# A change to a kernel

A Trainium2 kernel in raw Bass. Each change is traced through the code before it is run; then its result is given, and at the end why.

## The inputs

From the reference program:

~~~python
D_MODEL = 1024
BATCH = 1
SEQ = 256
DEPTH = 1
POOL_WINDOWS = (2, 4, 8, 16)
POOL_WIDTH = D_MODEL // 2
POOL_GROUP = POOL_WIDTH // len(POOL_WINDOWS)
HEAD_DIM = 64
N_HEADS = (D_MODEL // 2) // HEAD_DIM
N_KV_HEADS = 2
ATTN_WIDTH = N_HEADS * HEAD_DIM
KV_WIDTH = N_KV_HEADS * HEAD_DIM
WINDOW = 128
BLOCK = 128
ROPE_THETA = 500000.0
ROT_DIM = HEAD_DIM // 4
MIX_WIDTH = POOL_WIDTH + ATTN_WIDTH
IN_WIDTH = POOL_WIDTH + ATTN_WIDTH + 2 * KV_WIDTH
D_FF = 2816
EPS = 1e-6
NEG_INF = -1e30
CHUNK = 64
Q_BLOCK = 128
N_MEM = 256
SSD_HEADS = 16
SSD_HEAD_DIM = 64
SSD_D_INNER = SSD_HEADS * SSD_HEAD_DIM
SSD_GROUPS = 4
SSD_STATE = 128
SSD_CONV = 4
SSD_XBC = SSD_D_INNER + 2 * SSD_GROUPS * SSD_STATE
MLA_HEADS = 16
MLA_Q_RANK = 384
MLA_KV_RANK = 256
MLA_NOPE = 64
MLA_ROPE = 32
MLA_V = 64
ROPE_THETA_2 = 10000.0
MIX_WIDTH_2 = SSD_D_INNER + MLA_HEADS * MLA_V
IN_SSD = SSD_D_INNER + SSD_XBC + SSD_HEADS
IN_MLA = MLA_Q_RANK + MLA_KV_RANK + MLA_ROPE
MEM_HEADS = 4
def setup_inputs(seed=0):
    out = dict(first_inputs(seed))
    for name, value in second_inputs(seed + 1).items():
        if name != "x":
            out[name + "_2"] = value
    return out
def setup_inputs(seed=0):
    import zlib
    import numpy as np
    out = dict(_drawn_inputs(seed))
    spreads = {}
    factors = {'sinks': 5.391,
     'ffn2_post': 3.181,
     'norm_mix_w_2': 4.384,
     'ssd_conv_b_2': 8.0,
     'ssd_norm_w_2': 6.729,
     'mla_q_norm_w_2': 8.0,
     'mla_kv_norm_w_2': 8.0,
     'norm_memx_w_2': 8.0,
     'norm_mem_w_2': 8.0,
     'norm_ffn_w_2': 6.183,
     'ffn_conv_b_2': 26.319,
     'norm_final_w_2': 22.069,
     'ssd_d_2': 24.293}
    for name, (base, spread) in spreads.items():
        noise = np.random.default_rng([zlib.crc32(name.encode()), seed]).standard_normal(out[name].shape)
        drawn = base * np.exp(spread * noise) if base else spread * noise
        out[name] = __import__('jax').numpy.asarray(drawn.astype(out[name].dtype))
    for name, factor in factors.items():
        out[name] = (out[name] * factor).astype(out[name].dtype)
    return out
~~~

## The kernel

This version passes the check below. Parts that the changes do not touch are left out, as marked.

~~~python
from contextlib import ExitStack
import numpy as np
import concourse.bass as bass
from concourse import mybir
F32 = mybir.dt.float32
F32R = mybir.dt.float32r
BF16 = mybir.dt.bfloat16
I32 = mybir.dt.int32
ACT = mybir.ActivationFunctionType
ALU = mybir.AluOpType
AX = mybir.AxisListType
P = 128
TT = 2
# ... lines 14 to 25 left out
MH, NOPE, ROPE, MV = 16, 64, 32, 64
# ... lines 27 to 34 left out
NCH = DFF // FC
RING = 3
UW = 2048
# ... lines 38 to 44 left out
UNITS = _n
SPARE = {}
# ... lines 47 to 49 left out
HOME = {u: SPARE.get(u, (u - sum(v < u for v in SPARE)) % RING) for u in range(UNITS)}
HOME_BEFORE = {u: max((v for v in range(u) if HOME[v] == HOME[u]), default=None) for u in range(UNITS)}
# ... lines 52 to 54 left out
NIDX = {n: i for i, (n, _) in enumerate(NORMS)}
# ... lines 56 to 90 left out
def constants():
# ... lines 92 to 97 left out
    for g, w in enumerate(POOL_WINDOWS):
        m = ((t[:, None] <= t[None, :]) & (t[:, None] > t[None, :] - w)) / np.minimum(t + 1, w)[None, :]
        m = m - np.eye(S)
        at = C_BAND + g * 384
# ... lines 102 to 114 left out
def two_blocks(nc, a, consts, mla_rows, out):
    with ExitStack() as ctx:
        def sb(name, shape, dt=F32):
            return ctx.enter_context(nc.sbuf_tensor(name, shape, dt))
        def sem(name):
            return ctx.enter_context(nc.semaphore(name))
        raw = [sb(f"raw{i}", [P, UW]) for i in range(RING)]
        w_hi = [sb(f"w_hi{i}", [P, UW], F32R) for i in range(RING)]
        w_lo = [sb(f"w_lo{i}", [P, UW], F32R) for i in range(RING)]
# ... lines 124 to 127 left out
        hT_hi = sb("hT_hi", [P, 2, S], F32R)
        hT_lo = sb("hT_lo", [P, 2, S], F32R)
# ... lines 130 to 159 left out
        rec = sb("rec", [P, 2, TT, 4])
        conv_now = sb("conv_now", [P, 8, 2])
        k_rope = sb("k_rope", [P, TT, ROPE])
        sm = sb("sm", [P, 12, TT * SH])
        (mx3, neg3, sum3, rec3) = (sb(n, [P, MEMH * TT]) for n in ("mx3", "neg3", "sum3", "rec3"))
        with ExitStack() as under_arena:
            under_arena.enter_context(nc.sbuf_tensor("below_end_hT", [P, 4096], F32))
            end_hi = under_arena.enter_context(nc.sbuf_tensor("end_hi", [P, 2, S], F32R))
            end_lo = under_arena.enter_context(nc.sbuf_tensor("end_lo", [P, 2, S], F32R))
            under_arena.enter_context(nc.sbuf_tensor("below_spare", [P, 10592 - 4096 - 4 * S], F32))
            for i in range(2):
                w_hi.append(under_arena.enter_context(nc.sbuf_tensor(f"spare_hi{i}", [P, UW], F32R)))
                w_lo.append(under_arena.enter_context(nc.sbuf_tensor(f"spare_lo{i}", [P, UW], F32R)))
        arena = sb("arena", [P, 18784])
        def view(at, *dims):
            v = arena[:, at:at + int(np.prod(dims))]
            if len(dims) == 2:
                return v.rearrange("p (a b) -> p a b", a=dims[0])
            if len(dims) == 3:
                return v.rearrange("p (a b c) -> p a b c", a=dims[0], b=dims[1])
            return v
        rows = view(0, 4, P)
        act_in = view(0, TT, 512)
        u_s = view(0, 4, S)
        r_row = view(3072, S)
        diag = view(3328, TT, P)
        ones = view(3584, P)
        conv_y = view(1024, 4, S)
        silu_g = view(2048, 2, 256)
        act_s = view(2560, 2, 256)
        z1 = view(0, TT, 1280)
        qT1 = view(2560, 4, S)
        kT1 = view(3584, S)
        dT = view(3840, 4, S)
        pool_y = view(4864, TT, PW)
        o1 = view(5888, TT, PW)
        prob1 = [view(6912 + i * 512, 512) for i in range(2)]
        probT1 = [view(at, 512) for at in (7936, 9728)]
        w_pool_sb = view(8704, 4, P)
        pool_scale = view(9216, 512)
        zg = view(0, TT, D)
        tail = view(2048, TT, TAILW)
        xbcT = view(3424, 16, S)
        xbc_in = [view(7520 + i * 1024, TT, 512) for i in range(2)]
        xs_tok = view(7520, TT, D)
        conv_x = view(9568, 4, S)
        xdt = view(9568, TT, D)
        steps = view(11616, SH, P)
        decay = [view(13664 + i * 512, 4, P) for i in range(2)]
        cbm = view(14688, SG, 3 * P)
        y_ssd = view(16224, TT, D)
        qT2 = view(0, MH, S)
        rope_tmp = [view(7520 + 512 * i, TT, MH, ROT2 // 2) for i in range(4)]
        q_tok = view(4448, TT, MH, QK)
        o2T = view(7520, KT, S)
        k_tok = view(9568, TT, MH, QK)
        v_tok = view(12640, TT, MH * MV)
        kT2 = view(14688, MH, S)
        kT3 = view(4096, KT, S)
        v3 = view(6144, TT, D)
        qT3 = view(8192, KT, S)
        prob3 = [view(2048 + i * 512, 512) for i in range(2)]
        probT3 = [view(3072 + i * 512, 512) for i in range(2)]
        def prob(gi):
            return view(4448 + gi % 2 * 1536, 1536)
        def prob_T(gi):
            return view(9568 + gi % 2 * 1536, 1536)
        ps = ctx.enter_context(nc.psum_tensor("ps", [P, 8, 512], F32))
        dn = ps[:, 4:8, :].rearrange("p (t h) n -> p t (h n)", t=TT)
        y_banks = ps[:, 6:8, :].rearrange("p b n -> p (b n)")
        sums_of = lambda name: ssq_mla if name == "mla" else ssq
        factors_of = lambda name: rstd_mla if name == "mla" else rstd
        def banks(b, n):
            return ps[:, b:b + n, :].rearrange("p b n -> p (b n)")
        ident = cst[:, C_ID:C_ID + P]
        tri = cst[:, C_TRI:C_TRI + P]
        later = cst[:, C_GT:C_GT + P]
        ident_n = lambda n: cst[0:n, C_ID:C_ID + n]
        def bc(ap, n):
            return ap.unsqueeze(ap.ndim).broadcast_to(list(ap.shape) + [n])
# ... lines 240 to 246 stand in the diff
        (cols_ps, cols_ready, consts_bf, half_ready, exp_warm) = map(sem, (
            "cols_ps", "cols_ready", "consts_bf", "half_ready", "exp_warm"))
        (ang_ready, trig_ready) = map(sem, ("ang_ready", "trig_ready"))
        (ssq_done, rstd_done, scaled, xt_ps, xt_hi, xt_lo) = map(sem, (
            "ssq_done", "rstd_done", "scaled", "xt_ps", "xt_hi", "xt_lo"))
        (gu_ps, silu_done, s_ready, hT_ps, hT_hi_done, hT_lo_done) = map(sem, (
            "gu_ps", "silu_done", "s_ready", "hT_ps", "hT_hi_done", "hT_lo_done"))
        (end_hT_ps, end_hT_hi, end_hT_lo, half_done) = map(sem, (
            "end_hT_ps", "end_hT_hi", "end_hT_lo", "half_done"))
        first_in = sem("first_in")
        (first_rounded, first_resid) = map(sem, ("first_rounded", "first_resid"))
        (last_hi, last_lo, out_act, out_dve) = map(sem, (
            "last_hi", "last_lo", "out_act", "out_dve"))
        gain_done = sem("gain_done")
        (diag_ready, r_ps, r_ready, uT_ps, up_ready) = map(sem, (
            "diag_ready", "r_ps", "r_ready", "uT_ps", "up_ready"))
        (u_ready, taps_ready, tap2, tap1, tap0, conv_silu, conv_s) = map(sem, (
            "u_ready", "taps_ready", "tap2", "tap1", "tap0", "conv_silu", "conv_s"))
        (post_ssq_done, post_sum_done, post_rstd_done, post_t, x_half, x_ready) = map(sem, (
            "post_ssq_done", "post_sum_done", "post_rstd_done", "post_t", "x_half", "x_ready"))
        (z1_act, z1_dve, pool_half, dT_ps, dT_ready, pool_ps, pool_ready) = map(sem, (
            "z1_act", "z1_dve", "pool_half", "dT_ps", "dT_ready", "pool_ps", "pool_ready"))
        (rope1_done, qT1_ps, kT1_ps, qT1_ready, kT1_ready) = map(sem, (
            "rope1_done", "qT1_ps", "kT1_ps", "qT1_ready", "kT1_ready"))
        (sc1_ps, neg1_ready, p1_ready, arg1_ready, sexp1_ready, pT1_ps, pT1_act, pT1_dve, o1_ps, o1_ready) = map(sem, (
            "sc1_ps", "neg1_ready", "p1_ready", "arg1_ready", "sexp1_ready", "pT1_ps", "pT1_act", "pT1_dve", "o1_ps",
            "o1_ready"))
        (wa_factor0, wa_scaled0) = map(sem, ("wa_factor0", "wa_scaled0"))
        (sc_ps, negm_ready, p_ready, pT_ps, pT_ready, o_ps, o_ready) = map(sem, (
            "sc_ps", "negm_ready", "p_ready", "pT_ps", "pT_ready", "o_ps", "o_ready"))
        (in2_act, in2_dve, xbT_ps, conv_first, conv_tap, xbc_ready) = map(sem, (
            "in2_act", "in2_dve", "xbT_ps", "conv_first", "conv_tap", "xbc_ready"))
        (dt_arg, dt_exp, adt_ready, dt_ready, cum_ps, cum_exp, cb_ps, cbm_ready) = map(sem, (
            "dt_arg", "dt_exp", "adt_ready", "dt_ready", "cum_ps", "cum_exp", "cb_ps", "cbm_ready"))
        (off_read, side_added, y0_read, zs_ready, skip_added) = map(sem, (
            "off_read", "side_added", "y0_read", "zs_ready", "skip_added"))
        (xs_ps, xs_tok_ready, xdt_ready, skip_ready, xd_end_ready, steps_ready, dm_ps, dm_exp, dm_masked, y_ps,
         off_ps, y_ready) = map(sem, ("xs_ps", "xs_tok_ready", "xdt_ready", "skip_ready", "xd_end_ready",
                                      "steps_ready", "dm_ps", "dm_exp", "dm_masked", "y_ps", "off_ps", "y_ready"))
        (q2_act, q2_dve, kv_ps, kv_act, kv_dve, k_rope_done, k_rope_spread, rope2_done, mT_ps, mT_act,
         mT_dve) = map(sem, ("q2_act", "q2_dve", "kv_ps", "kv_act", "kv_dve", "k_rope_done",
                             "k_rope_spread", "rope2_done", "mT_ps", "mT_act", "mT_dve"))
        (m_act, m_dve, m3_act, m3_dve) = map(sem, ("m_act", "m_dve", "m3_act", "m3_dve"))
        (pT3_act, rec_ready, recT_ps, recT_ready, o2_hi, o2_lo) = map(sem, (
            "pT3_act", "rec_ready", "recT_ps", "recT_ready", "o2_hi", "o2_lo"))
        (q3_ready, p3_scaled, o3_hi, o3_lo) = map(sem, ("q3_ready", "p3_scaled", "o3_hi", "o3_lo"))
        (act_step, dve_step, pool_step) = map(sem, ("act_step", "dve_step", "pool_step"))
        def kt_of(name):
            parts = dict(NORMS)[name]
            return -(-sum(parts) // P) if parts else KT
        def kts(name, k=0):
            i = NIDX[name]
            return sum(kt_of(n) * (TT if n in BY_TILE else 1) for n, _ in NORMS[:i]) + k
        def turn_at(name, t, k):
            b = (4 + 2 * t, 2, 5 + 2 * t, 3)[k // 2]
            return ps[:, b, k % 2 * P:k % 2 * P + P]
        REAL = [n for n, p in NORMS if p]
        def parts_done(name):
            return sum(TT * len(dict(NORMS)[n]) for n in REAL[:REAL.index(name) + 1])
        END = {name: U0[name] + n for name, n in LAYERS}
        PART0 = {"wp": 1}
        COL0 = {"wp": 512}
        def pT1_is(engine, w):
            if w in PT_BY_ACT:
                engine.wait_ge(pT1_act, PT_BY_ACT.index(w) + 1)
            else:
                engine.wait_ge(pT1_dve, w - sum(v < w for v in PT_BY_ACT) + 1)
        def wa_at(t, k):
            return ps[:, 3 - t, k * P:k * P + P]
        def heads_of(w, v):
            t, heads = WINDOWS[w]
            return v[:, t * HEADS + heads[0]:t * HEADS + heads[-1] + 1]
        TURN_BANK = {n: 4 if n in ("f0", "win", "f1", "in2", "f2") else
                     2 if n == "mla" else 3 if n == "out_ssd" else 0 for n, _ in NORMS}
        MT_BANK = (0, 1, 2, 7)
        XU = ["f0", "wout", "f1", "out_ssd", "out_mla", "mo", "f2"]
        POST = ["f0", "wout", "f1", "final"]
        POST_SCALE = {"f0": 2.0, "wout": 1.0, "f1": 2.0, "final": 1.0}
        XS_OF = {"f0": 0, "win": 1, "f1": 2, "in2": 3, "mq": 5, "f2": 6}
        def hT_n(fc):
# ... lines 327 to 350 left out
        def _(sp):
            def load(k, dst_src, c=0):
                if not isinstance(c, int) or k + 3 * c >= RING:
                    sp.wait_ge(resid, 3 * c + (k - RING + 1))
                for i, (dst, src) in enumerate(dst_src):
                    first = isinstance(c, int) and k == 0 and i < 2
                    sp.dma_start(dst, src).then_inc(first_in if first else weights_in[k % RING], 16)
# ... lines 358 to 369 left out
            def down(k, w, c):
                src = w.rearrange("(c k p) n -> c k p n", k=2, p=P)
                dst = raw[k % RING][:, :].rearrange("p (k n) -> p k n", k=2)
                rows_ = w.rearrange("(c p) n -> p c n", p=P)
                return [(dst[:, j], rows_[:, bass.ds(2 * c + j, 1), :].rearrange("p c n -> p (c n)")) for j in range(2)]
            def feed_forward(name, gu, dw):
# ... lines 376 to 381 left out
                load(u + 4, down(u + 4, dw, 0))
                with sp.Fori(0, NCH - 2) as j:
                    load(u + 5, gate_up(u + 5, gu, 0, j + 2), j)
                    load(u + 6, gate_up(u + 6, gu, 1, j + 2), j)
                    load(u + 7, down(u + 7, dw, j + 1), j)
                k = u + 3 * NCH - 1
                load(k, down(k, dw, NCH - 1))
# ... lines 389 to 406 left out
            for n, c in enumerate(IN2_CHUNKS):
# ... lines 408 to 434 left out
            for t in range(TT):
                for h, done in enumerate((out_act, out_dve)):
                    c = slice(512 * h, 512 * h + 512)
# ... lines 438 to 441 left out
        def _(act):
# ... lines 443 to 449 left out
            def split(k, c=0):
# ... lines 451 to 456 left out
                act.activation(w_hi[HOME[k]][:, 0:n], raw[k % RING][:, 0:n], ACT.Copy).then_inc(rounded, 1)
            def split_first(k, part, n):
                c = slice(UW // n * part, UW // n * part + UW // n)
# ... lines 460 to 463 left out
                act.activation(w_hi[k][:, c], raw[k][:, c], ACT.Copy).then_inc(rounded if part == n - 1 else first_rounded, 1)
            def squares(name, tiles=range(TT)):
                parts = dict(NORMS)[name]
                if parts:
                    for i, src in enumerate(mem_parts[name]):
# ... lines 469 to 485 left out
            def turned(name, first, n):
                parts = dict(NORMS)[name]
                for k in range(first, first + n):
# ... lines 489 to 499 left out
            def turned_tile(name, t, first=0, n=KT):
                for k in range(first, first + n):
# ... lines 502 to 551 left out
            def chunk(f, conv, k, c, peeled):
# ... lines 553 to 593 left out
                elif conv:
# ... lines 595 to 610 left out
                    act.activation(hT_hi[:, :, :], act_s[:, :, :], ACT.Copy).then_inc(hT_hi_done, 1)
                elif peeled == NCH - 1:
                    for t in range(TT):
                        act.wait_ge(end_hT_ps, TT * f + t + 1)
                        act.activation(hT_half(hT_hi, t), hT_half(ps[:, 2, :].rearrange("p (q n) -> p q n", q=2), t),
# ... lines 616 to 618 left out
                else:
                    act.wait_ge(hT_ps, j + (hT_n(fc) + 1))
                    act.activation(hT_hi[:, :, :].rearrange("p a b -> p (a b)"), ps[:, 2, :],
# ... lines 622 to 680 left out
            def attention(first, n):
                for gi in range(first, first + n):
                    exps(gi)
                    split(U0["out_ssd"] + gi - first + 2)
# ... lines 685 to 699 left out
            def window_exps(w):
# ... lines 701 to 705 left out
                for i, h in enumerate(heads):
# ... lines 707 to 812 left out
            for t in range(TT):
                act.activation(xs_tok[:, t, :], dn[:, t, :], ACT.Copy).then_inc(xs_tok_ready, 1)
# ... lines 815 to 896 left out
            act.activation(v3[:, 0, :], dn[:, 0, :], ACT.Copy).then_inc(m_act, 1)
# ... lines 898 to 940 left out
        def _(pool):
# ... lines 942 to 981 left out
            for i, name in enumerate(["positions", "positions_2"]):
# ... lines 983 to 985 left out
            for i, name in enumerate(["ssd_dt_bias_2", "ssd_a_log_2", "ssd_d_2"]):
# ... lines 987 to 1058 left out
        def _(dve):
# ... lines 1060 to 1068 left out
            def split(k, c=0):
# ... lines 1070 to 1072 left out
                dve.wait_ge(rounded, 3 * c + (k + 1))
                TTn(w_lo[HOME[k]][:, 0:n], raw[k % RING][:, 0:n], w_hi[HOME[k]][:, 0:n].bitcast(F32),
                    ALU.subtract).then_inc(resid, 1)
            def split_first(k, part, n):
                c = slice(UW // n * part, UW // n * part + UW // n)
                if part == n - 1:
                    dve.wait_ge(rounded, k + 1)
                else:
                    dve.wait_ge(first_rounded, (0, 3, 4)[k] + part + 1)
                TTn(w_lo[k][:, c], raw[k][:, c], w_hi[k][:, c].bitcast(F32),
                    ALU.subtract).then_inc(resid if part == n - 1 else first_resid, 1)
            def rstd_is(name):
                dve.wait_ge(rstd_done, REAL.index(name) + 1)
            def scaled_input(name):
                parts = dict(NORMS)[name]
                if name in SCALE_FIRST:
                    rstd_is(name)
                    at = COL0.get(name, 0)
                    for i, src in enumerate(mem_parts[name]):
# ... lines 1092 to 1097 left out
            def turned(name, first, n):
                parts = dict(NORMS)[name]
                for k in range(first, first + n):
# ... lines 1101 to 1113 left out
            def turned_tile(name, t, first=0, n=KT):
                for k in range(first, first + n):
# ... lines 1116 to 1120 left out
            def times_gain(name, t):
                i = POST.index(name)
                for h in range(2):
# ... lines 1124 to 1128 left out
                    c = slice(512 * h, 512 * h + 512)
                    TTn(xs[:, t, c], ps[:, 4 + 2 * t + h, :], gain_row[:, c], ALU.mult).then_inc(post_t, 1)
            def into_x(name, t):
# ... lines 1132 to 1134 left out
                for h in range(2):
                    c = slice(512 * h, 512 * h + 512)
# ... lines 1137 to 1148 left out
            def add_to_x(name):
                dve.wait_ge(unit_used, END[name])
                for t in range(TT):
                    TTn(X[:, t, :], dn[:, t, :], X[:, t, :], ALU.add).then_inc(x_ready, 1)
            def add_half(name, t, h):
                half_is_done(dve, name, t, h)
                c = slice(512 * h, 512 * h + 512)
                TTn(X[:, t, c], dn[:, t, c], X[:, t, c], ALU.add).then_inc(x_ready if h else x_half, 1)
# ... lines 1157 to 1159 left out
            def chunk(f, conv, k, c, peeled):
# ... lines 1161 to 1195 left out
                if conv and peeled == NCH - 1:
                    def last_tap(tap, p):
                        back = 2 - tap
                        for i, q in enumerate((p, p + 2)):
# ... lines 1200 to 1221 left out
                elif conv:
# ... lines 1223 to 1234 left out
                    TTn(hT_lo[:, :, :], act_s[:, :, :], hT_hi[:, :, :].bitcast(F32), ALU.subtract).then_inc(hT_lo_done, 1)
                elif peeled == NCH - 1:
                    for t in range(TT):
                        dve.wait_ge(end_hT_hi, TT * f + t + 1)
                        TTn(hT_half(hT_lo, t), hT_half(ps[:, 2, :].rearrange("p (q n) -> p q n", q=2), t),
                            hT_half(hT_hi, t).bitcast(F32), ALU.subtract).then_inc(end_hT_lo, 1)
                    split(k + 5)
                else:
                    dve.wait_ge(hT_hi_done, j + (hT_n(fc) + 1))
                    TTn(hT_lo[:, :, :].rearrange("p a b -> p (a b)"), ps[:, 2, :],
                        hT_hi[:, :, :].rearrange("p a b -> p (a b)").bitcast(F32), ALU.subtract).then_inc(hT_lo_done, 1)
            n1 = ROT1 // 2
            def angles():
# ... lines 1248 to 1253 left out
                for half in range(2):
                    for b, (lo, n) in enumerate(((0, n1), (n1, ROT2 // 2))):
# ... lines 1256 to 1334 left out
            def attn_out_lo(gi):
                dve.wait_ge(o2_hi, gi + 1)
                dve.wait_ge(o_ready, gi + 1)
                pair = slice(2 * gi, 2 * gi + 2)
                TTn(xT_lo[:, pair, :], o2T[:, pair, :], xT_hi[:, pair, :].bitcast(F32), ALU.subtract).then_inc(o2_lo, 1)
            def side_add(i):
                dve.wait_ge(unit_used, U0["out_ssd"] + i + 1)
                c = slice(256 * i, 256 * i + 256)
# ... lines 1343 to 1379 left out
            def window_out(t):
                c = slice(t * HEADS, t * HEADS + HEADS)
# ... lines 1382 to 1448 left out
            def dt_and_x():
# ... lines 1450 to 1471 left out
                for t in range(TT):
                    dve.wait_ge(xs_tok_ready, t + 1)
                    TTn(xdt[:, t, :].rearrange("p (h n) -> p h n", h=SH), dn[:, t, :].rearrange("p (h n) -> p h n", h=SH),
                        bc(dtv[:, t, :], SP_), ALU.mult).then_inc(xdt_ready, 1)
            def masked_cb():
                for i, g in enumerate(CB_ORDER):
# ... lines 1478 to 1617 left out
            nc.vector.tensor_copy(v3[:, 1, :], dn[:, 1, :]).then_inc(m_dve, 1)
            def mem_max(h):
                dve.wait_ge(sc_ps, 2 * MG + h + 1)
                c = slice(h * TT, h * TT + TT)
# ... lines 1622 to 1628 left out
            def mem_scale(h):
                c = slice(h * TT, h * TT + TT)
# ... lines 1631 to 1670 left out
            def final_gain(t, h):
                c = slice(512 * h, 512 * h + 512)
# ... lines 1673 to 1695 left out
        def _(pe):
            def product(out_, lhs, rhs, first, last, **kw):
                (lh, ll), (rh, rl) = lhs, rhs
                pe.matmul(out_, lh, rh, start=first, stop=False, **kw)
# ... lines 1700 to 1703 left out
            def wt(k, at, n):
                return w_hi[HOME[k]][:, at:at + n], w_lo[HOME[k]][:, at:at + n]
            def norm(name, first=0, n=None):
                if name in SCALE_FIRST and first == 0:
                    pe.wait_ge(scaled, SCALE_FIRST.index(name) + 1)
                src = {"mla": tail[:, :, T_Q:T_Q + QR + KVR]}.get(name, xs if name in SCALE_FIRST else X)
                for t in range(TT):
# ... lines 1711 to 1715 left out
                    for k in range(first, first + (n or kt_of(name))):
# ... lines 1717 to 1737 left out
            def first_chunk(name, k, done0=None):
                for t in range(TT):
                    for half in range(2):
# ... lines 1741 to 1745 left out
                        for r in range(4):
# ... lines 1747 to 1752 left out
                            elif t == 0:
                                pe.wait_ge(resid, k + half + 1)
# ... lines 1755 to 1761 left out
            def rows_there(name, i):
                pe.wait_ge(resid, U0[name] + i + 1)
# ... lines 1764 to 1767 left out
                        pe.wait_ge(o2_lo, i + 1)
                    elif name == "wout":
                        xT_there("wp" if i >= 2 else "wa", 2 * (i % 2) + r + (0 if i >= 2 else 4))
                    else:
                        xT_there(name, 2 * i + r)
            def row_half(name, i, r, t, h):
                return product(dn[:, t, 512 * h:512 * h + 512], xT(2 * i + r, t), wt(U0[name] + i, 1024 * r + 512 * h, 512),
                               i == 0 and r == 0, i == 3 and r == 1)
            def by_rows(name, i, between=None):
                rows_there(name, i)
                for r in range(2):
                    if r and between is not None:
                        between()
                    for t in range(TT):
                        for h in range(2):
                            last = row_half(name, i, r, t, h)
                last.then_inc(unit_used, 1)
            def rows_by_tile(name):
                rows_there(name, 2)
                for t in range(TT):
                    for r in range(2):
                        for h in range(2):
                            last = row_half(name, 2, r, t, h)
                    if t:
                        last.then_inc(unit_used, 1)
                    else:
                        rows_there(name, 3)
                    for h in range(2):
                        for r in range(2):
                            last = row_half(name, 3, r, t, h)
                        last.then_inc(unit_used if t and h else half_done, 1)
            def turned_result(name):
                for i in range(4):
                    k = U0[name] + i
                    pe.wait_ge(resid, k + 1)
                    for ft in range(KT):
                        if i == 0 or ft == 0:
                            xT_there(name, max(2 * i + 1, ft // 2 * 2 + 1))
                        for r in range(2):
                            hi, lo = wt(k, 1024 * r + P * ft, P)
                            out_ = ps[:, ft // 2, ft % 2 * S:ft % 2 * S + S]
                            row_tile = 2 * i + r
                            last = product(out_, (hi, lo), (xT_hi[:, row_tile, :], xT_lo[:, row_tile, :]),
                                           row_tile == 0 and ft % 2 == 0, row_tile == KT - 1, skip_group_check=True)
                    last.then_inc(unit_used, 1)
            def chunk(k, b, n=512):
                for half in range(2):
                    pe.wait_ge(resid, k + half + 1)
                    for t in range(TT):
                        for r in range(4):
                            last = product(ps[:, b + t, 0:n], xT(4 * half + r, t), wt(k + half, n * r, n),
                                           half == 0 and r == 0, half == 1 and r == 3)
                    last.then_inc(unit_used, 1)
            def narrow(k, b, nk, at, n, stride, there=None):
                pe.wait_ge(resid, k + 1)
                for t in range(TT):
                    for r in range(nk):
                        if t == 0 and there is not None:
                            xT_there(there, r)
                        last = product(ps[:, (b + t) % 8, 0:n], xT(r, t), wt(k, stride * r + at, n), r == 0, r == nk - 1)
                return last
            def gate_up(k, j, between=None):
                for half in range(2):
                    pe.wait_ge(resid, 3 * j + (k + half + 1))
                    for t in range(TT):
                        if between is not None and half == 0 and t == 1:
                            between()
                        for r in range(4):
                            last = product(ps[:, t, :], xT(4 * half + r, t), wt(k + half, 512 * r, 512),
                                           half == 0 and r == 0, half == 1 and r == 3)
                        if half == 1 and t == 0:
                            last.then_inc(gu_ps, 1)
                    last.then_inc(unit_used, 1)
            def down_part(k, r, t, first):
                for h in range(2):
                    last = product(dn[:, t, 512 * h:512 * h + 512],
                                   (hT_hi[:, r, t * P:t * P + P], hT_lo[:, r, t * P:t * P + P]),
                                   wt(k, 1024 * r + 512 * h, 512), first and r == 0, False)
                return last
            def down_half(k, r, t, h, hi, lo):
# ... lines 1848 to 1860 stand in the diff
                    last = down_part(k, r, t, False)
                return last
            def end_turn(f, t):
                pe.wait_ge(s_ready, 2 * (f * NCH + NCH - 1) + t + 1)
                if t:
                    pe.wait_ge(end_hT_lo, TT * f + 1)
                for q in range(2):
                    last = pe.transpose(ps[:, 2, q * S + t * P:q * S + t * P + P], act_s[:, t, q * P:q * P + P], ident)
                last.then_inc(end_hT_ps, 1)
            def factor_row():
                pe.wait_ge(diag_ready, 3)
                pe.matmul(ps[:, 6, 0:S], ones, diag[:, :, :].rearrange("p a b -> p (a b)"), start=True,
                          stop=True).then_inc(r_ps, 1)
            def conv_up(k, j, c):
                for half in range(2):
                    pe.wait_ge(resid, 3 * j + (k + half + 1))
                    for n in range(16):
                        r, q = (n // 4, n % 4) if half == 0 else (n % 4, (0, 2, 1, 3)[n // 4])
                        if half == 0 and n < 2 and c > 1:
                            pe.wait_ge(u_ready, 2 * j + (2 * c - 3 + n))
                        last = product(ps[:, q % 2, q // 2 * S:q // 2 * S + S], wt(k + half, 512 * r + P * q, P),
                                       (xT_hi[:, 4 * half + r, :], xT_lo[:, 4 * half + r, :]),
                                       half == 0 and r == 0 and q < 2, half == 1 and r == 3, skip_group_check=True)
                        if half == 1 and n == 7:
                            last.then_inc(gu_ps, 1)
                    last.then_inc(unit_used, 1)
            def turn(f, conv, j, c):
                if conv:
                    for t in range(TT):
                        pe.wait_ge(up_ready, t + 1)
                        for q in range(4):
                            last = pe.transpose(ps[:, 2 + q // 2, q % 2 * S + t * P:q % 2 * S + t * P + P],
                                                act_in[:, t, q * P:q * P + P], ident)
                    last.then_inc(uT_ps, 1)
                else:
                    for t in range(TT):
                        pe.wait_ge(s_ready, 2 * j + (2 * (f * NCH + c) + t + 1))
                        for q in range(2):
                            last = pe.transpose(ps[:, 2, q * S + t * P:q * S + t * P + P],
                                                act_s[:, t, q * P:q * P + P], ident)
                    last.then_inc(hT_ps, 1)
            def small_columns():
                pe.wait_ge(rows_in, 16 * (len(ROWS) + 3))
                for i, n in enumerate(ROW_TILES):
                    last = pe.transpose(ps[:, 3, COL_AT[i]:COL_AT[i] + n], rows[0:n, i, :], ident_n(n))
                last.then_inc(cols_ps, 1)
            def feed_forward(f, conv):
# ... lines 1908 to 1913 stand in the diff
                    turn(f, conv, 0, 0)
                    conv_up(u + 2, 0, 1)
                    pe.wait_ge(r_ready, 1)
# ... lines 1917 to 1923 stand in the diff
                    if conv:
# ... lines 1925 to 1931 stand in the diff
                    small_columns()
                if conv:
                    conv_up(u + 3 * NCH - 4, 0, NCH - 1)
                else:
# ... lines 1936 to 1942 stand in the diff
                    down_tile(k9, 0)
                    end_turn(f, 0)
                    last = down_tile(k9, 1)
                    last.then_inc(unit_used, 1)
                    end_turn(f, 1)
                for t in range(TT):
                    if not conv:
                        pe.wait_ge(end_hT_lo, TT * f + t + 1)
                    pe.wait_ge(resid, k10 + 1)
                    for n in range(4):
                        h, r = (n % 2, n // 2) if conv and t == 0 else (n // 2, n % 2)
                        if conv and t == 0 and n == 2:
                            pe.wait_ge(last_lo, 2)
                        last = down_half(k10, r, t, h, *((end_hi, end_lo) if conv else (hT_hi, hT_lo)))
                        if r == 1:
                            last.then_inc(unit_used if t and h else half_done, 1)
            def scores(gi):
                kind, g, nk, hg, dv = GROUPS[gi]
                if gi and GROUPS[gi - 1][0] == kind:
                    pe.wait_ge(p_ready, 2 * gi)
                at = 0
                for t in range(TT):
                    if gi == 0:
                        pe.wait_ge(mT_act, 7 + t)
                        pe.wait_ge(mT_dve, 5 + 2 * t)
                    n = nk[t] * P
                    keys = slice(0, n)
                    for h in range(hg):
                        head = hg * g + h
                        out_ = banks(0, 3)[:, at + h * n:at + h * n + n]
                        last = pe.matmul(out_, qT2[0:QK + 2, head, t * P:t * P + P], kT2[0:QK + 2, head, keys],
                                         start=True, stop=True)
                    last.then_inc(sc_ps, 1)
                    at += hg * n
            def turn_probs(gi):
                kind, g, nk, hg, dv = GROUPS[gi]
                pe.wait_ge(p_ready, 2 * gi + 2)
                if gi:
                    pe.wait_ge(pT_ready, gi)
                for h in range(hg):
                    for i, block in enumerate((h, hg + 2 * h, hg + 2 * h + 1)):
                        at = (3 * h + i) * P
                        last = pe.transpose(banks(3, 3)[:, at:at + P], prob(gi)[:, block * P:block * P + P], ident)
                last.then_inc(pT_ps, 1)
            def turn_factors(gi):
                pe.wait_ge(rec_ready, gi + 1)
                if gi:
                    pe.wait_ge(o_ready, gi)
                for pair in range(2):
                    for t in range(TT):
                        at = pair * S + t * P
                        last = pe.transpose(ps[:, 6, at:at + P], o2T[:, 2 * gi + t, pair * P:pair * P + P], ident)
                last.then_inc(recT_ps, 1)
            def weighted(gi):
                kind, g, nk, hg, dv = GROUPS[gi]
                pe.wait_ge(pT_ready, gi + 1)
                if gi == 3:
                    pe.wait_ge(pT3_act, 1)
                pe.wait_ge(recT_ready, gi + 1)
                for pair in range(2):
                    for kt in range(TT):
                        for h in range(2 * pair, 2 * pair + 2):
                            v = v_tok[:, kt, (4 * g + h) * MV:(4 * g + h + 1) * MV]
                            rows_ = slice(h % 2 * MV, h % 2 * MV + MV)
                            last = pe.matmul(ps[rows_, 6, pair * S + kt * P:pair * S + S], v,
                                             prob_T(gi)[:, 3 * h * P + kt * S:3 * h * P + S + kt * P],
                                             start=(kt == 0), stop=(kt == 1), skip_group_check=True)
                last.then_inc(o_ps, 1)
            def out_ssd(i, t, between=None):
                k = U0["out_ssd"] + i
                if t == 0:
                    pe.wait_ge(resid, k + 1)
                    if i:
                        pe.wait_ge(side_added, i)
                for r in range(KT):
                    if i == 0 and t == 0:
                        xT_there("out_ssd", r)
                    if r == 4 and between is not None:
                        between()
                    last = product(ps[:, 7, t * 256:t * 256 + 256], xT(r, t), wt(k, 256 * r, 256), r == 0, r == KT - 1)
# ... lines 2023 to 2028 left out
            def pool_part(half, t, rs):
                if half == 1 and t == 0 or half == 0:
                    pe.wait_ge(resid, u + 4 + half)
# ... lines 2032 to 2035 left out
            def window_scores(w):
# ... lines 2037 to 2043 left out
                for i in range(len(heads)):
                    for v in (w, w + 1):
                        h = WINDOWS[v][1][i]
                        at = h // 4 * HD
                        last = pe.matmul(ps[:, v % 2, i * n:i * n + n], qT1[at:at + HD, h % 4, t * P:t * P + P],
                                         kT1[at:at + HD, 0:n], start=False, stop=True, skip_group_check=True)
# ... lines 2050 to 2058 left out
            def window_weighted(w):
                pT1_is(pe, w)
                t, heads = WINDOWS[w]
                for i, h in enumerate(heads):
# ... lines 2063 to 2075 left out
            def wout_first(t, r):
                k = U0["wout"]
                if t == 0 and r == 0:
                    pe.wait_ge(resid, k + 1)
                pe.wait_ge(xt_lo, kts("wa", 4 * t + r + 1))
                for h in range(2):
                    last = product(dn[:, t, 512 * h:512 * h + 512], xT(r, t), wt(k, 1024 * r + 512 * h, 512), r == 0, False)
# ... lines 2083 to 2121 left out
            for g in range(4):
# ... lines 2123 to 2125 left out
                last = pe.matmul(out_[:, P:S], z1[:, 1, g * P:g * P + P], cst[:, at + S:at + S + P], start=False, stop=True,
                                 skip_group_check=True)
# ... lines 2128 to 2166 left out
            def z_part(n, half, t, rs):
                k = in2_unit0(n) + half
                pe.wait_ge(resid, k + 1)
# ... lines 2170 to 2181 left out
            for t in range(TT):
                for ft in range(8):
                    last = pe.transpose(dn[:, t, ft * P:ft * P + P], xbcT[:, ft, t * P:t * P + P], ident)
# ... lines 2185 to 2189 left out
            for g in CB_ORDER:
                if g == 0:
                    pe.wait_ge(in2_act, 7)
                for i, (s_, l_) in enumerate(((0, 0), (1, 1), (0, 1))):
# ... lines 2194 to 2252 left out
            for s_ in range(4):
                k = U0["kvup"] + s_ // 2
                pe.wait_ge(resid, k + 1)
# ... lines 2256 to 2301 left out
            pe.wait_ge(resid, k + 1)
            pe.wait_ge(o2_lo, 1)
            for t in range(TT):
# ... lines 2305 to 2307 left out
                for r in range(2):
                    for h in range(2):
                        last = product(dn[:, t, 512 * h:512 * h + 512], xT(r, t), wt(k, 1024 * r + 512 * h, 512),
# ... lines 2311 to 2324 left out
            def mem_q(h, between=None):
# ... lines 2326 to 2328 left out
                pe.wait_ge(resid, k + 1)
                for r in range(KT):
# ... lines 2331 to 2334 left out
                    for j in range(2):
                        last = product(ps[:, MEM_Q_BANK[h], j * S:j * S + S], wt(k, 256 * r + P * j, P),
                                       (xT_hi[:, r, :], xT_lo[:, r, :]), r == 0 and j == 0, r == KT - 1,
                                       skip_group_check=True)
# ... lines 2339 to 2394 left out
def kernel(**inputs):
# ... lines 2396 to 2404 left out
    for name, v in zip(("shape_constants", "mla_mask_rows"), constants()):
        arrays[name] = v
        fixed.append(nc.dram_tensor(name, v.shape, F32, kind="ExternalInput").ap())
# ... lines 2408 to 2411 left out
~~~

## The check

Each version is built for the chip and then run in the instruction-level simulator with its race detector on. The run must end, and the outputs must be finite and agree with the reference within bounds. A version can fail by a data race, a semaphore race, a deadlock, NaN or inf, wrong values, a read of memory that it has not written, or a refusal by the build. The simulator fills memory that was never written with NaN and refuses most reads of bytes that still belong to an earlier tile. The race detector takes semaphore waits and drains, with what follows from them, as order. Queue order serves between TensorE's matmuls and transposes, except in the row-tile case below; on another engine it does not order a compute instruction's write after an earlier compute instruction's read, whatever the distance. It also counts as data races, when nothing orders them, two engines on one PSUM bank and 32-partition quadrant, reads included; two matmuls from different row tiles of one tiling mode into one bank and quadrant; and two Pool instructions in which different Q7 cores both read or both write the same 16 partitions, the cores being counted from each operand's start partition. A wait on an engine's compute instruction covers its earlier compute instructions. Most reads of SBUF or PSUM bytes last written under another tensor's name are refused, padding included.

## Change 1, to the kernel above

~~~diff
--- before.py
+++ after.py
@@ -240,7 +240,7 @@
         def bh(ap, n):
             return ap.unsqueeze(1).broadcast_to([ap.shape[0], n] + list(ap.shape[1:]))
         weights_in = [sem(f"weights_in{i}") for i in range(RING)]
-        (rounded, resid, unit_used) = map(sem, ("rounded", "resid", "unit_used"))
+        (rounded, resid, unit_used, dn_rows) = map(sem, ("rounded", "resid", "unit_used", "dn_rows"))
         x_in = [sem(f"x_in{t}") for t in range(TT)]
         (small_in, pos_in, ident_in, rows_in, gain_in, mem_in, mask_rows_in, out_written) = map(sem, (
             "small_in", "pos_in", "ident_in", "rows_in", "gain_in", "mem_in", "mask_rows_in", "out_written"))
@@ -1848,13 +1848,26 @@
                 return product(dn[:, t, 512 * h:512 * h + 512],
                                (hi[:, r, t * P:t * P + P], lo[:, r, t * P:t * P + P]),
                                wt(k, 1024 * r + 512 * h, 512), False, r == 1)
-            def down(k, j, n_hT, first):
+            def down(k, j, n_hT, first, phases):
                 pe.wait_ge(hT_lo_done, j + n_hT)
                 pe.wait_ge(resid, 3 * j + (k + 1))
+                for phase in range(4):
+                    if phase or not first:
+                        pe.wait_ge(dn_rows, 4 * j + (phases + phase))
+                    last = down_phase(k, phase, first)
+                last.then_inc(unit_used, 1)
+            def down_phase(k, phase, first):
+                t, swap = phase % 2, phase // 2
                 for r in range(2):
-                    for t in range(TT):
-                        last = down_part(k, r, t, first)
-                last.then_inc(unit_used, 1)
+                    for n, (lhs, rhs) in enumerate(((hT_hi, w_hi), (hT_hi, w_lo), (hT_lo, w_hi))):
+                        for h in range(2):
+                            at = 64 * (h ^ swap)
+                            last = pe.matmul(dn[:, t, 512 * h:512 * h + 512], lhs[at:at + 64, r, t * P:t * P + P],
+                                             rhs[HOME[k]][at:at + 64, 1024 * r + 512 * h:1024 * r + 512 * h + 512],
+                                             start=(first and phase < 2 and r == 0 and n == 0), stop=False)
+                            if (phase == 0 and r + n + h == 0) or (phase < 3 and r * n * h == 2):
+                                last.then_inc(dn_rows, 1)
+                return last
             def down_tile(k, t):
                 pe.wait_ge(resid, k + 1)
                 for r in range(2):
@@ -1908,6 +1921,7 @@
                 name = f"f{f}"
                 u = U0[name]
                 n_hT = hT_n(f * NCH)
+                dn0 = 4 * (NCH - 2) * f
                 first_chunk(name, u, gu_ps)
                 if conv:
                     factor_row()
@@ -1917,7 +1931,7 @@
                 else:
                     pe.wait_ge(s_ready, 2 * f * NCH + 1)
                     gate_up(u + 2, 0, lambda: turn(f, conv, 0, 0))
-                down(u + 4, 0, n_hT + 1, True)
+                down(u + 4, 0, n_hT + 1, True, dn0)
                 if not conv:
                     turn(f, conv, 0, 1)
                 with pe.Fori(0, NCH - 3) as j:
@@ -1925,7 +1939,7 @@
                         conv_up(u + 5, j, 2)
                     else:
                         gate_up(u + 5, j)
-                    down(u + 7, j, n_hT + 2, False)
+                    down(u + 7, j, n_hT + 2, False, dn0 + 4)
                     if not conv:
                         turn(f, conv, j, 2)
                 if f == 0:
@@ -1936,7 +1950,7 @@
                     gate_up(u + 3 * NCH - 4, 0)
                 k9, k10 = u + 3 * NCH - 2, u + 3 * NCH - 1
                 if conv:
-                    down(k9, 0, n_hT + NCH - 1, False)
+                    down(k9, 0, n_hT + NCH - 1, False, dn0 + 4 * (NCH - 2))
                     pe.wait_ge(last_lo, 1)
                 else:
                     pe.wait_ge(hT_lo_done, n_hT + NCH - 1)
~~~

### Trace

1. Hunks in order.
- Semaphores: one new name, `dn_rows`, joins the `rounded, resid, unit_used` tuple.
- `down`: gains `phases`. It now runs four `down_phase` calls with waits on `dn_rows`. Each phase issues 64-row matmuls from `hT_hi`/`hT_lo` and `w_hi`/`w_lo` into `dn` (PSUM banks 4 to 7).
- `feed_forward`: `dn0 = 4 * (NCH - 2) * f`.
- First `down` call: passes `dn0`.
- Loop call: passes `dn0 + 4`.
- Conv call for `k9`: passes `dn0 + 4 * (NCH - 2)`.

2. Semaphore space. The printed `sem` calls add up to about 155, so the new one makes about 156. The Trainium skill's overview gives 256 per NeuronCore, of which some are reserved; this likely does not run out. No SBUF or PSUM is added. The tuple has four names on each side.

3. Which bank and which rows does each phase use? `t, swap = phase % 2, phase // 2` and `at = 64 * (h ^ swap)`, and `dn[:, t, 512*h:...]` is bank 4+2t+h.
- Phase 0: bank 4 from rows 0-63, bank 5 from rows 64-127.
- Phase 1: bank 6 from rows 0-63, bank 7 from rows 64-127.
- Phase 2: bank 4 from rows 64-127, bank 5 from rows 0-63.
- Phase 3: bank 6 from rows 64-127, bank 7 from rows 0-63.

Inside a phase, `at` depends only on h, so each bank sees one row tile for all r and n. Neighbouring instructions alternate row tiles but also alternate banks. Over two phases every bank receives both halves of the contraction for r = 0, 1 and all three hi/lo terms, twelve matmuls per phase. The sum is complete.

4. Do the accumulation flags still hold? `start=(first and phase < 2 and r == 0 and n == 0)` fires for h = 0 and h = 1 in phases 0 and 1, once for each of banks 4 to 7. It is the first matmul of this group there. M is 128, so the zero region is all four quadrants of the one bank. Phases 2 and 3 never start, so they add onto set bits. Later downs have `first` False and also add. No start lands twice in a bank.

5. Increments on `dn_rows` in one `down`. The condition `phase == 0 and r + n + h == 0` gives one, on the very first matmul. The condition `phase < 3 and r * n * h == 2` needs r=1, n=2, h=1, the last matmul of phases 0, 1 and 2. That makes four: first of phase 0, end of 0, end of 1, end of 2. The two conditions never hold together. Phase 3's last carries only `unit_used`.

6. Waits, first down of f0 (`phases` = 0, j = 0, first). Phase 0 does not wait.
- Phase 1 waits for 1, the first matmul already issued.
- Phase 2 waits for 2, the end of phase 0, which used banks 4 and 5 from the opposite rows.
- Phase 3 waits for 3, the end of phase 1, which used banks 6 and 7.

The marked matmul is the h=1 one, while the other row tile's last one (h=0) stands just before it. Is that one covered? The TensorE page has matmuls starting and ending in program order, tiles included, and the check lets a wait cover an engine's earlier instructions. It is covered.

7. Loop trip j = 0 (`phases` = 4). Phase 0 waits for 4, the end of the previous down's phase 2: same banks 4 and 5, swapped rows. Phase 1 waits for 5, the first matmul of this phase 0. It needs the previous phase 3 (banks 6, 7), which has no mark of its own. That phase was issued before the matmul giving 5, so a wait on 5 covers it. Phases 2 and 3 wait for 6 and 7, the ends of phases 0 and 1 here.

With DFF 2816 and a 256-wide chunk, NCH is 11. A middle trip j = 3 waits 16 to 19, with 16 made by the trip before. The last trip, j = 7, waits 32 to 35 and ends at 36.

8. Totals between layers. For f0, the first down plus NCH-3 = 8 trips is 9 downs, 36 increments, equal to 4*(NCH-2). `dn0` for f1 is 36, for f2 72. The conv layer has one down more (`k9`). Would that shift a later `dn0`? The printed names put conv with f2: the non-conv counts `f * NCH` and the POST list hold f0 and f1, and `ffn_conv_b_2` is of the second block. No feed-forward comes after it. Its `k9` call waits from 72 + 36 = 108, the end of phase 2 in the last trip; the count is right.

9. Could a wait be met by another increment, or hang? All increments come from TensorE matmuls in order, and the waiter is the same queue. Nothing after a wait can raise the count before that wait passes. Every awaited mark is already issued, and its matmul needs nothing further. Neither a semaphore race nor a hang appears.

10. Neighbours that use the whole array on banks 4 to 7. Before the first down there are full transposes, and `factor_row` in bank 6, whose reader is waited for by `r_ready`. After the non-conv loop, `down_tile(k9, 0)` follows `hT_lo_done >= n_hT + NCH - 1`. The transposes behind that count (`turn` in trip 7) are issued after that trip's `down`, so the wait covers every row-tiled write.

In the conv layer, `down_half` follows phases 2 and 3 with a `last_lo` wait that need not cover them. Is this a row-tile conflict? A full 128-row matmul is not another row tile of the 64-row mode. The fault is defined for row tiles of one tiling mode, so queue order serves here. It closes, though with less margin than the swapped phases.

11. Operand legality. lhs and rhs start at the same partition, 0 or 64, and each covers 64 rows. Output is 128 partitions by 512 fp32, one bank. `window_scores` already uses 64-row operands at 0 and 64 with 128 outputs, though in fp32; the tiling section of the TensorE page allows row starts at 0/32/64/96. Both operands are F32R, as in `wt`. `rhs[HOME[k]]` indexes the same lists, and columns reach 2048 = UW.

12. Releases. `down` still waits for `hT_lo_done` and `resid` first, so all halves are written before being read. `unit_used` still comes once, on the last matmul, which completes last, so slots and hT are freed no earlier than their final read. `down_part` remains for `down_tile`.

13. Weighing: no fault found. The riskiest new access is phase 1 of each later down, writing banks 6 and 7 with the row tiles swapped against the previous phase 3. `pe.wait_ge(dn_rows, 4 * j + (phases + phase))`, met by phase 0's first matmul, closes it. What doubt remains is over 64-row F32R operands in the builder and the full-array `down_half` after phase 3. The forecast is that it passes.

Verdict before the run: it passes the check (chance of passing: 84 in 100).

### Result

The version passed the check. It also gave the right result on a Trainium2 chip.

## Why change 1 passed

A near version failed with a data race:

~~~text
PsumBankConflict: PSUM bank conflict (core 0): PE WRITE(ps) and the earlier PE WRITE(ps) both use PSUM bank 5, partitions 0-31, and nothing orders them: the earlier instruction is PE instruction #124 and engine PE is only synchronized with PE instructions through #86. PSUM collision: two Tensor Engine matmuls from different row tiles (stationary operands at SBUF partitions 64 and 0, tiling mode 64x128) write the same PSUM bank quadrant (partitions 0-127 and 0-127) without ordering. The PE array runs different row tiles of one tiling mode concurrently; on trn2 this is NRT error 1004 (PSUM_COLLISION) at 4 or more fp32 columns per matmul and silently wrong sums at 1-2 columns.
[cut]
~~~

From that version to this one (the hunks that bear on the fault; 5 others are left out):

~~~diff
--- before.py
+++ after.py
@@ -1849,18 +1849,23 @@
                                (hi[:, r, t * P:t * P + P], lo[:, r, t * P:t * P + P]),
                                wt(k, 1024 * r + 512 * h, 512), False, r == 1)
-            def down(k, j, n_hT, first):
+            def down(k, j, n_hT, first, phases):
                 pe.wait_ge(hT_lo_done, j + n_hT)
                 pe.wait_ge(resid, 3 * j + (k + 1))
+                for phase in range(4):
+                    if phase or not first:
+                        pe.wait_ge(dn_rows, 4 * j + (phases + phase))
+                    last = down_phase(k, phase, first)
+                last.then_inc(unit_used, 1)
+            def down_phase(k, phase, first):
+                t, swap = phase % 2, phase // 2
                 for r in range(2):
-                    last = down_rows(k, r, first and r == 0)
-                last.then_inc(unit_used, 1)
-            def down_rows(k, r, first):
-                order = [(0, 0, 0), (0, 1, 1), (1, 0, 0), (1, 1, 1), (0, 1, 0), (0, 0, 1), (1, 1, 0), (1, 0, 1)]
-                for n, (lhs, rhs) in enumerate(((hT_hi, w_hi), (hT_hi, w_lo), (hT_lo, w_hi))):
-                    for m, (t, h, half) in enumerate(order):
-                        rows_ = slice(64 * half, 64 * half + 64)
-                        last = pe.matmul(dn[:, t, 512 * h:512 * h + 512], lhs[rows_, r, t * P:t * P + P],
-                                         rhs[HOME[k]][rows_, 1024 * r + 512 * h:1024 * r + 512 * h + 512],
-                                         start=(first and n == 0 and m < 4), stop=False, skip_group_check=True)
+                    for n, (lhs, rhs) in enumerate(((hT_hi, w_hi), (hT_hi, w_lo), (hT_lo, w_hi))):
+                        for h in range(2):
+                            at = 64 * (h ^ swap)
+                            last = pe.matmul(dn[:, t, 512 * h:512 * h + 512], lhs[at:at + 64, r, t * P:t * P + P],
+                                             rhs[HOME[k]][at:at + 64, 1024 * r + 512 * h:1024 * r + 512 * h + 512],
+                                             start=(first and phase < 2 and r == 0 and n == 0), stop=False)
+                            if (phase == 0 and r + n + h == 0) or (phase < 3 and r * n * h == 2):
+                                last.then_inc(dn_rows, 1)
                 return last
             def down_tile(k, t):
~~~

A bank changes row tiles only between phases, because `at = 64 * (h ^ swap)` depends on `h` and `swap` alone and the bank on `t` and `h`. Phase 2 returns to banks 4 and 5 from the other 64 rows, phase 3 to banks 6 and 7. Within a layer's `down` calls, each change stands behind `pe.wait_ge(dn_rows, 4 * j + (phases + phase))`.

The tightest place is phase 1 of a later down. The previous phase 3 has no mark, yet phase 1 awaits this phase 0's first matmul, issued after it. TensorE matmuls complete in program order (skill page), and a wait covers the engine's earlier instructions (check).

The near version changed tiles inside one sequence without a wait. Its `order` writes bank 5 from rows 64 at `(0, 1, 1)` and from rows 0 at `(0, 1, 0)`, three matmuls apart. The message names bank 5 and stationary partitions 64 and 0, with PE synchronized only through #86 and the earlier write at #124, so that is likely the pair.

The deciding rule is in the message and the PSUM page: two row tiles of one tiling mode may not write one bank and quadrant unordered. Both put it as error 1004 at 4 or more columns; these matmuls have 512.

The trace in hindsight. The forecast was right. Step 7 decided it: phase 1 of a later down waits for 5 when `phases` is 4, and that mark comes after the unmarked phase 3. Recounted: four marks per down; nine downs make 36; trip 7 waits 32 to 35; the `k9` call starts from 108.

Step 8 inferred that the conv layer is f2, and step 11 that `HD` is 64; those lines are left out. The result settles the two doubts of step 13: the builder takes the 64-row F32R operands, and `down_half` after phase 3 passes both the detector and the chip run.

To carry over. When a matmul is split into row tiles of one tiling mode that accumulate in one PSUM bank and quadrant, list for each bank every change of start row between such matmuls and find a completion wait or an explicit drain between the two sides, across loop trips too; TensorE queue order alone does not serve there.
